# A change to a kernel

A Trainium2 kernel in Tile for eight cores. Each change is traced through the code before it is run; then its result is given, and at the end why.

## The reference

~~~python
import math
import jax, jax.numpy as jnp
from jax import lax
import numpy as np
D_MODEL = 1024
BATCH = 1
SEQ = 1024
DEPTH = 1
CHUNK = 64
HEAD_DIM = 64
POOL_WINDOWS = (2, 4, 8, 16)
POOL_WIDTH = D_MODEL // 4
POOL_GROUP = POOL_WIDTH // len(POOL_WINDOWS)
DSA_WIDTH = 3 * D_MODEL // 8
DSA_HEADS = DSA_WIDTH // HEAD_DIM
FOX_WIDTH = 3 * D_MODEL // 8
FOX_HEADS = FOX_WIDTH // HEAD_DIM
MIX_WIDTH = POOL_WIDTH + DSA_WIDTH + FOX_WIDTH
IDX_HEADS = 8
IDX_DIM = 32
DSA_TOPK_MAX = 256
DSA_QBLOCK = 32
FOX_QBLOCK = 128
RMS_EPS = 1e-6
IN_SIZES = (
    POOL_WIDTH, POOL_WIDTH,
    DSA_WIDTH, DSA_WIDTH, DSA_WIDTH, DSA_WIDTH,
    IDX_HEADS * IDX_DIM, IDX_DIM, IDX_HEADS,
    FOX_WIDTH, FOX_WIDTH, FOX_WIDTH, FOX_WIDTH,
    FOX_HEADS,
)
IN_COLS = 2 * POOL_WIDTH + 4 * DSA_WIDTH + IDX_HEADS * IDX_DIM + IDX_DIM + IDX_HEADS + 4 * FOX_WIDTH + FOX_HEADS
kernel_name = 'hybrid_pool_dsa_fox_chunk_causal'
def rmsnorm(x, g):
    xf = x.astype(jnp.float32)
    y = xf * lax.rsqrt(jnp.mean(xf * xf, axis=-1, keepdims=True) + RMS_EPS)
    return (y * g.astype(jnp.float32)).astype(x.dtype)
def split_columns(z):
    parts = []
    off = 0
    for n in IN_SIZES:
        parts.append(z[..., off:off + n])
        off += n
    return parts
def pool_mixer(v, w_grp, scale):
    B, L, _ = v.shape
    vf = v.astype(jnp.float32)
    cs = jnp.pad(jnp.cumsum(vf, axis=1), ((0, 0), (1, 0), (0, 0)))
    t = jnp.arange(L)
    outs = []
    for gi, w in enumerate(POOL_WINDOWS):
        sl = slice(gi * POOL_GROUP, (gi + 1) * POOL_GROUP)
        c = cs[:, :, sl]
        lo = jnp.maximum(t + 1 - w, 0)
        win_sum = c[:, t + 1] - c[:, lo]
        cnt = (t + 1 - lo).astype(jnp.float32)[None, :, None]
        outs.append(win_sum / cnt - vf[:, :, sl])
    p = jnp.stack(outs, axis=2).astype(v.dtype)
    y = jnp.einsum('blgc,gcd->blgd', p, w_grp).reshape(B, L, POOL_WIDTH)
    return y * scale
def dsa_mixer(q, k, v, iq, ik, iw, topk):
    B, L, H, dh = q.shape
    n_blocks = L // DSA_QBLOCK
    key_pos = jnp.arange(L)
    sm_scale = 1.0 / math.sqrt(dh)
    gather = jax.vmap(lambda arr, idx: arr[idx])
    def block(bi):
        start = bi * DSA_QBLOCK
        qb = lax.dynamic_slice_in_dim(q, start, DSA_QBLOCK, axis=1)
        iqb = lax.dynamic_slice_in_dim(iq, start, DSA_QBLOCK, axis=1)
        iwb = lax.dynamic_slice_in_dim(iw, start, DSA_QBLOCK, axis=1)
        qpos = start + jnp.arange(DSA_QBLOCK)
        limit = (qpos // CHUNK + 1) * CHUNK
        dots = jnp.einsum('bqhd,bsd->bqhs', iqb, ik).astype(jnp.float32)
        score = jnp.einsum('bqh,bqhs->bqs', iwb.astype(jnp.float32), jax.nn.relu(dots))
        admissible = key_pos[None, None, :] < limit[None, :, None]
        score = jnp.where(admissible, score, -jnp.inf)
        _, sel = lax.top_k(score, topk)
        valid = sel < limit[None, :, None]
        kg = gather(k, sel)
        vg = gather(v, sel)
        s = jnp.einsum('bqhd,bqkhd->bqhk', qb, kg).astype(jnp.float32) * sm_scale
        s = jnp.where(valid[:, :, None, :], s, -jnp.inf)
        p = jax.nn.softmax(s, axis=-1).astype(v.dtype)
        return jnp.einsum('bqhk,bqkhd->bqhd', p, vg)
    o = lax.map(block, jnp.arange(n_blocks))
    return jnp.transpose(o, (1, 0, 2, 3, 4)).reshape(B, L, H, dh)
def fox_mixer(q, k, v, log_f):
    B, L, H, dh = q.shape
    sm_scale = 1.0 / math.sqrt(dh)
    F = jnp.transpose(jnp.cumsum(log_f, axis=1), (0, 2, 1))
    outs = []
    for bi in range(L // FOX_QBLOCK):
        s0 = bi * FOX_QBLOCK
        e = s0 + FOX_QBLOCK
        s = jnp.einsum('bqhd,bkhd->bhqk', q[:, s0:e], k[:, :e]).astype(jnp.float32) * sm_scale
        s = s + F[:, :, s0:e, None] - F[:, :, None, :e]
        mask = jnp.arange(s0, e)[:, None] >= jnp.arange(e)[None, :]
        s = jnp.where(mask[None, None], s, -jnp.inf)
        p = jax.nn.softmax(s, axis=-1).astype(v.dtype)
        outs.append(jnp.einsum('bhqk,bkhd->bqhd', p, v[:, :e]))
    return jnp.concatenate(outs, axis=1)
def setup_float32(seed: int = 0) -> dict:
    key = jax.random.key(0)
    ks = jax.random.split(key, 9)
    x = jax.random.normal(ks[0], (BATCH, SEQ, D_MODEL), jnp.float32)
    w_in = jax.random.normal(ks[1], (DEPTH, D_MODEL, IN_COLS), jnp.float32) * D_MODEL ** -0.5
    norm_g = 1.0 + 0.02 * jax.random.normal(ks[2], (DEPTH, D_MODEL), jnp.float32)
    pool_w = jax.random.normal(ks[3], (DEPTH, len(POOL_WINDOWS), POOL_GROUP, POOL_GROUP), jnp.float32) * POOL_GROUP ** -0.5
    pool_scale = 1.0 + 0.1 * jax.random.normal(ks[4], (DEPTH, POOL_WIDTH), jnp.float32)
    fox_bf = 3.0 + 0.5 * jax.random.normal(ks[5], (DEPTH, FOX_HEADS), jnp.float32)
    w_out = jax.random.normal(ks[6], (DEPTH, MIX_WIDTH, D_MODEL), jnp.float32) * MIX_WIDTH ** -0.5
    final_g = 1.0 + 0.02 * jax.random.normal(ks[7], (D_MODEL,), jnp.float32)
    return {'x': x, 'w_in': w_in, 'norm_g': norm_g, 'pool_w': pool_w, 'pool_scale': pool_scale,
            'fox_bf': fox_bf, 'w_out': w_out, 'final_g': final_g}
def reference_float32(x, w_in, norm_g, pool_w, pool_scale, fox_bf, w_out, final_g):
    B, L, _ = x.shape
    topk = min(DSA_TOPK_MAX, L // 4)
    idx_w_scale = IDX_HEADS ** -0.5
    for layer in range(DEPTH):
        h = rmsnorm(x, norm_g[layer])
        z = jnp.einsum('bld,dc->blc', h, w_in[layer])
        (pv, pg, dq, dk, dv, dg, iq, ik, iw, fq, fk, fv, fg, ff) = split_columns(z)
        a_out = pool_mixer(pv, pool_w[layer], pool_scale[layer]) * jax.nn.silu(pg)
        b_o = dsa_mixer(dq.reshape(B, L, DSA_HEADS, HEAD_DIM), dk.reshape(B, L, DSA_HEADS, HEAD_DIM),
                        dv.reshape(B, L, DSA_HEADS, HEAD_DIM), iq.reshape(B, L, IDX_HEADS, IDX_DIM),
                        ik, iw * idx_w_scale, topk)
        b_out = b_o.reshape(B, L, DSA_WIDTH) * jax.nn.silu(dg)
        log_f = jax.nn.log_sigmoid(ff.astype(jnp.float32) + fox_bf[layer].astype(jnp.float32))
        c_o = fox_mixer(fq.reshape(B, L, FOX_HEADS, HEAD_DIM), fk.reshape(B, L, FOX_HEADS, HEAD_DIM),
                        fv.reshape(B, L, FOX_HEADS, HEAD_DIM), log_f)
        c_out = c_o.reshape(B, L, FOX_WIDTH) * jax.nn.silu(fg)
        mixed = jnp.concatenate([a_out, b_out, c_out], axis=-1)
        x = x + jnp.einsum('blc,cd->bld', mixed, w_out[layer])
    return rmsnorm(x, final_g)
_drawn_inputs = setup_float32
def setup_float32(seed=0):
    import zlib
    import numpy as np
    out = dict(_drawn_inputs(seed))
    spreads = {}
    factors = {'norm_g': 5.933, 'fox_bf': 4.402, 'final_g': 2.861}
    for name, (base, spread) in spreads.items():
        noise = np.random.default_rng([zlib.crc32(name.encode()), seed]).standard_normal(out[name].shape)
        drawn = base * np.exp(spread * noise) if base else spread * noise
        out[name] = __import__('jax').numpy.asarray(drawn.astype(out[name].dtype))
    for name, factor in factors.items():
        out[name] = (out[name] * factor).astype(out[name].dtype)
    return out
def setup_inputs():
    return {k: jnp.asarray(v).astype(jnp.bfloat16) for k, v in setup_float32(0).items()}
def reference(**inputs):
    out = reference_float32(**{k: v.astype(jnp.float32) for k, v in inputs.items()})
    return jax.tree.map(lambda v: v.astype(jnp.bfloat16), out)
~~~

## The kernel

This version passes the check below. Parts that the changes do not touch are left out, as marked.

~~~python
import contextlib
import numpy as np
from concourse import mybir
import concourse.bass as bass
from concourse.libnrt import PhysicalAddress, get_dma_mask_from_physical, logical_to_physical_core_id
F32 = mybir.dt.float32
F16 = mybir.dt.float16
BF = mybir.dt.bfloat16
ALU = mybir.AluOpType
ACT = mybir.ActivationFunctionType
GROUPS = [list(range(8))]
NITER = 9
NEG = -30000.0
def input_shard_spec():
    return {}
def _consts():
    p = np.arange(128)
    g, i = p // 16, p % 16
    lim = np.zeros((8, 128, 8), np.float32)
    pool = np.zeros((8, 128, 8, 128), np.float16)
    for c in range(8):
# ... lines 22 to 24 left out
        lim[c, :, 0] = pos
        lim[c, :, 1] = n
        lim[c, :, 2] = 1024.0 / n2
# ... lines 28 to 32 left out
        lim[c, :, 3] = 1 - 1024.0 / n2
        lim[c, :, 2] = 1024.0 / n2 * (hi - lo) ** 2
        lim[c, :, 5] = -1024.0 / n2
        lim[c, :, 6] = -lo / (hi - lo)
        lim[c, :, 7] = np.where(n > 256, 3e38, -1e29)
        hpos = 128 * g + 16 * ((c + 7) % 8) + i
        for wi, wd in enumerate((2, 4, 8, 16)):
# ... lines 40 to 49 left out
    cst = np.zeros((128, 408), np.float32)
    q2 = np.arange(128)
    cst[:, 0:128] = np.eye(128)
    cst[:, 128:256] = (q2[:, None] % 16 == (np.arange(128) // 8)[None, :])
    cst[:, 256:384] = (q2[:, None] <= q2[None, :])
    cst[:, 384:392] = (q2[:, None] // 16 == np.arange(8)[None, :])
    cst[:, 392:408] = (q2[:, None] // 8 == np.arange(16)[None, :])
    return lim, pool, cst
def kernel(tc, ins, outs):
    nc = tc.nc
    x, w_in, norm_g, pool_w = ins["x"], ins["w_in"], ins["norm_g"], ins["pool_w"]
    pool_scale, fox_bf, w_out, final_g = ins["pool_scale"], ins["fox_bf"], ins["w_out"], ins["final_g"]
    out = outs[0]
    lim_t, pool_t, cst_t = _consts()
    lim_d = nc.inline_tensor(lim_t, name="limtab")
    pool_d = nc.inline_tensor(pool_t, name="pooltab")
# ... lines 66 to 71 stand in the diff
        sb = es.enter_context(tc.sbuf_pool(name="sb", bufs=1))
        wk = es.enter_context(tc.sbuf_pool(name="wk", bufs=2))
        ps = es.enter_context(tc.psum_pool(name="ps", bufs=2))
        es.enter_context(tc.manual_schedule())
        def T(shape, dt, name, tag=None):
            if tag:
                return sb.tile(shape, dt, name=name, tag=tag)
            return sb.tile(shape, dt, name=name)
        def big():
            return ps.tile([128, 1024], F32, name="big", tag="big", bufs=3)
        def small(shape=(128, 512), dt=F32):
            return ps.tile(list(shape), dt, name="small", tag="small", bufs=2)
        mm = nc.tensor.matmul
        dma = nc.sync.dma_start
        vec, act, pl = nc.vector, nc.scalar, nc.gpsimd
        def later(inst, after):
            tc.add_manual_dep(inst.ins, after.ins.name, mybir.DependencyInfo(mybir.DependencyClass.Sync, mybir.DependencyReason.DATA), reason="later")
        def bcast(dst, src, **kw):
            with tc.collective(replica_groups=GROUPS, shared_outs=[dst], sems=1) as cc:
                o = kw.pop("view", dst)
                cc.remote_dma_broadcast_einops(o, src, remote_sem=cc.sems[0], **kw)
                cc.wait_inc(cc.sems[0], 16, acquire=[dst])
        ROWS = dict(repeat="R (g i) f -> S (R i) g f", sizes=dict(i=16))
        HV = [slice(0, 4), slice(4, 8)]
        H2 = [slice(0, 512), slice(512, 1024)]
        cst = T([128, 408], BF, "cst")
# ... lines 98 to 103 stand in the diff
        widx = T([128, 8, 296], BF, "widx", tag="s_e")
        dma(out=widx[:], in_=wv[:, :, 2048:2344])
        wff = T([128, 8, 6], BF, "wff")
        dma(out=wff[:], in_=wv[:, :, 3880:3886])
        bfB = T([128, 6], BF, "bfB")
        dma(out=bfB[:], in_=fox_bf[0:1, :].broadcast_to([128, 6]))
        wk_ = [T([128, 8, 384], BF, "wk%d" % a, tag="t_wk%d" % a) for a in range(2)]
        wv_ = [T([128, 8, 384], BF, "wv%d" % a, tag="t_wv%d" % a) for a in range(2)]
        wq_ = [T([128, 8, 384], BF, "wq%d" % a, tag="t_wq%d" % a) for a in range(2)]
        wg_ = [T([128, 8, 384], BF, "wg%d" % a) for a in range(2)]
        wp = T([128, 8, 512], BF, "wp")
# ... lines 115 to 123 stand in the diff
        def const(v, name):
            t = T([128, 1], F32, name)
            vec.memset(t[:], v)
            return t
        tiny, one1, mhalf = const(1e-20, "tiny"), const(1.0, "one1"), const(-0.5, "mhalf")
        th = const(0.5, "th")
        wrm = T([128, 512], F16, "wrm")
        vec.memset(wrm[:], 0.0)
        L = T([128, 1152], F16, "L")
        key = T([128, 1024], F32, "key", tag="s_c")
        pl.iota(key[:], pattern=[[1, 1024]], base=0, channel_multiplier=0, allow_small_or_imprecise_dtypes=True)
        key8 = T([128, 8], F32, "key8")
        pl.tensor_copy(key8[:], key[:, 0:8])
        on32 = T([128, 128], F32, "on32")
        pl.memset(on32[:], 1.0)
        on16 = T([128, 128], F16, "on16")
        pl.memset(on16[:], 1.0)
        idb = cst[:, 0:128]
        idn = T([128, 128], F16, "idn")
        pl.tensor_copy(idn[:], idb)
        id32 = T([128, 128], F32, "id32")
        pl.tensor_copy(id32[:], idb)
        sel = T([128, 24], F32, "sel")
        pl.tensor_copy(sel[:], cst[:, 384:408])
        pl.memset(L[:].bitcast(F32), 0.0)
        vos = [T([128, 6, 65], F16, "vo%d" % a) for a in range(2)]
        for a in range(2):
            pl.memset(vos[a][:, :, 64:65], 1.0)
        psc_ = ps.tile([128, 1024], F32, name="score", tag="big", bufs=3)
        def warm(n):
            for _ in range(n):
                mm(psc_[:, 0:512], wrm[:, 0:128], wrm[:], start=True, stop=True)
        warm(9)
        junkA = T([128, 1024], BF, "junkA")
        def rstd(xt, name):
            ss = T([128, 1], F32, "ss" + name)
            act.activation(out=junkA[:], in_=xt, func=ACT.Square, scale=1.0 / 32, accum_out=ss[:])
            r = T([128, 1], F32, "r" + name)
# ... lines 162 to 171 stand in the diff
        warm(2)
        xg = T([128, 8, 128], F32, "xg", tag="s_f")
        hb = T([128, 8, 128], BF, "hb")
        lb = T([128, 8, 128], BF, "lb")
        for s in HV:
            vec.tensor_tensor(out=xg[:, s, :], in0=px[:, s, :], in1=gT[:, s, None].broadcast_to([128, 4, 128]), op=ALU.mult)
        ro = rstd(xo[:], "o")
        dg = T([128, 128], F32, "dg")
        pl.tensor_scalar(out=dg[:], in0=id32[:], scalar1=ro[:], scalar2=None, op0=ALU.mult)
        for s in HV:
            act.copy(hb[:, s, :], xg[:, s, :])
            vec.tensor_tensor(out=lb[:, s, :], in0=xg[:, s, :], in1=hb[:, s, :], op=ALU.subtract)
        pl.memset(Qa[0][64:67], -1.0)
        for a in range(2):
            pl.memset(Qa[a][64:65].bitcast(F32), 0.0)
        pi = big()
        for k in range(8):
            mm(pi[:, 0:296], hb[:, k, :], widx[:, k, :], start=(k == 0), stop=False)
        prb = small()
        mm(prb[:, 0:128], on32[:], dg[:], start=True, stop=True)
        for k in range(8):
            mm(pi[:, 0:296], lb[:, k, :], widx[:, k, :], start=False, stop=(k == 7))
        warm(3)
        rB = T([128, 128], F32, "rB")
        act.copy(rB[:], prb[:, 0:128])
        hT = T([128, 8, 128], F16, "hT")
        for s in HV:
            vec.tensor_tensor(out=hT[:, s, :], in0=xg[:, s, :], in1=rB[:, None, :].broadcast_to([128, 4, 128]), op=ALU.mult)
        zi = T([128, 296], F32, "zi")
        act.activation(out=zi[:, 256:296], in_=pi[:, 256:296], func=ACT.Copy, scale=ro[:])
        ziop = act.activation(out=zi[:, 0:256], in_=pi[:, 0:256], func=ACT.Copy, scale=ro[:])
        k3 = T([128, 96], F16, "k3")
        vec.tensor_copy(k3[:, 0:32], zi[:, 256:288])
        vec.tensor_tensor(out=k3[:, 32:64], in0=zi[:, 256:288], in1=k3[:, 0:32], op=ALU.subtract)
        vec.tensor_copy(k3[:, 64:96], zi[:, 256:288])
        pk = small([96, 128], F16)
        nc.tensor.transpose(pk[:], k3[:], idn[:])
        k3T = T([96, 128], F16, "k3T")
# ... lines 210 to 217 stand in the diff
        iqv = zi[:, 0:256].rearrange("p (h d) -> p h d", h=8)
        q3 = T([128, 8, 96], F16, "q3")
        act.copy(q3[:, :, 32:64], iqv)
        vec.tensor_copy(q3[:, :, 0:32], iqv)
        vec.tensor_tensor(out=q3[:, :, 64:96], in0=iqv, in1=q3[:, :, 0:32], op=ALU.subtract)
        A = T([128, 16, 8], F32, "A")
        pl.tensor_tensor(
            out=A[:], in0=cst[:, 128:256].rearrange("p (q h) -> p q h", h=8),
            in1=zi[:, None, 288:296].broadcast_to([128, 16, 8]), op=ALU.mult)
        u = T([128, 6], F32, "u")
        vec.tensor_tensor(out=u[:], in0=pff[:, 0:6], in1=bfB[:], op=ALU.add)
        ua = T([128, 6], F32, "ua")
        act.activation(out=ua[:], in_=u[:], func=ACT.Abs)
        act.activation(out=ua[:], in_=ua[:], func=ACT.Exp, scale=-1.0)
        act.activation(out=ua[:], in_=ua[:], func=ACT.Ln, bias=one1[:])
        lf = T([128, 6], F32, "lf")
        lfop = vec.scalar_tensor_tensor(out=lf[:], in0=u[:], scalar=0.0, in1=ua[:], op0=ALU.min, op1=ALU.subtract)
        lfg = T([128, 8, 6], F32, "lfg")
        bcast(lfg[:], lf[:], **ROWS)
        def proj_T(w3, pt, ts=range(3)):
            for t in ts:
                for k in range(8):
                    mm(pt[:, 128 * t:128 * t + 128], w3[:, k, 128 * t:128 * t + 128], hT[:, k, :], start=(k == 0), stop=(k == 7))
        def k_evac(a, pt):
            kT = T([64, 16, 6, 8], F16, "kT%d" % a)
            v = pt[:, 0:384].rearrange("p (t g i) -> p t g i", t=3, i=16)
            d = kT[:].rearrange("p i (t two) g -> p two t g i", two=2)
            act.copy(d[:, 0], v[0:64])
            op = act.copy(d[:, 1], v[64:128])
            bcast(Kg[a][0:64], kT[:].rearrange("p i h g -> p (i h g)"), view=Kg[a][0:64].rearrange("p (r i) h g -> p r (i h g)", r=8), repeat="R p f -> S p R f")
            return op
        def v_mm(a, pv):
            for k in range(8):
                mm(pv[:, 0:384], hT[:, k, :], wv_[a][:, k, :], start=(k == 0), stop=(k == 7))
        def v_evac(a, pv):
            op = act.copy(vos[a][:, :, 0:64], pv[:, 0:384].rearrange("p (h d) -> p h d", d=64))
            bcast(Vg[a][:], vos[a][:].rearrange("p h d -> p (h d)"), **ROWS)
            return op
        def q_evac(a, pt, on_act):
            v = pt[:, 0:384].rearrange("p (t q) -> p t q", q=128)
            d = Qa[a][0:64].rearrange("p (t two) q -> p two t q", two=2)
            for j in range(2):
                if on_act:
                    act.activation(out=d[:, j], in_=v[64 * j:64 * j + 64], func=ACT.Copy, scale=0.125)
                else:
                    vec.tensor_scalar(out=d[:, j], in0=v[64 * j:64 * j + 64], scalar1=0.125, scalar2=None, op0=ALU.mult)
        pkq = big()
        proj_T(wk_[0], pkq[:, 0:512], ts=[0, 1])
        pq = small([96, 8, 128], F16)
        for h in range(8):
            nc.tensor.transpose(pq[:, h, :], q3[:, h, :], idn[:])
        plw = small()
        mm(plw[:, 0:8], A[:].rearrange("p q h -> p (q h)"), sel[:, 0:8], start=True, stop=True)
        proj_T(wk_[0], pkq[:, 0:512], ts=[2])
        iqT = T([96, 128, 8], F16, "iqT", tag="t_iqT")
        act.copy(iqT[:, 64:128, :].rearrange("p q h -> p h q"), pq[:, :, 64:128])
        vec.tensor_copy(iqT[:, 0:64, :].rearrange("p q h -> p h q"), pq[:, :, 0:64])
        iwc = T([128, 8], F32, "iwc")
        vec.tensor_copy(iwc[:], plw[:, 0:8])
        vec.tensor_tensor(
# ... lines 278 to 287 stand in the diff
        l16 = T([128, 2, 48], F16, "l16")
        lgv = lfg[:].rearrange("p g h -> p (g h)")
        pl.tensor_copy(l16[:, 0], lgv)
        pl.tensor_tensor(out=l16[:, 1], in0=lgv, in1=l16[:, 0], op=ALU.subtract)
        maskC = T([128, 1024], F16, "maskC")
        Rs = {}
        pds = {}
        def dots(g):
            n = 128 * (g + 1)
            pd = big() if g >= 4 else small()
            for h0 in range(0, n, 512):
                m = min(512, n - h0)
                rhs = ikg[:].rearrange("p r (g i) -> p g r i", i=16)[:, h0 // 128:(h0 + m) // 128]
                mm(pd[:, h0:h0 + m], iqT[:, 16 * g:16 * g + 16, :].rearrange("p q h -> p (q h)"), rhs, start=True, stop=True)
            pds[g] = pd
        def relu(g):
# ... lines 304 to 308 left out
            if g % 2 == 1:
                act.activation(out=R[:, 0:n], in_=pds[g][:, 0:n], func=ACT.Relu)
# ... lines 311 to 313 left out
        def score(g):
            n = 128 * (g + 1)
            for h0 in range(0, n, 512):
                m = min(512, n - h0)
                mm(psc_[:, h0:h0 + m], L[:, 128 * g:128 * g + 128], Rs[g][:, h0:h0 + m], start=(g == 7), stop=(g == (0 if h0 == 0 else 4)))
        def dr(*gs):
            for g in gs:
# ... lines 321 to 359 stand in the diff
        vec.bn_aggr(out=mv[:], in_=bst[:])
        vec.scalar_tensor_tensor(out=m2[:], in0=mv[:, 0:1], scalar=lim[:, 3:4], in1=mv[:, 0:1], op0=ALU.mult, op1=ALU.mult)
        vec.scalar_tensor_tensor(out=va[:], in0=m2[:], scalar=mv[:, 1:2], in1=tiny[:], op0=ALU.add, op1=ALU.max)
        vec.tensor_scalar(out=va[:], in0=va[:], scalar1=lim[:, 2:3], scalar2=None, op0=ALU.mult)
        vec.tensor_scalar(out=nb[:], in0=mv[:, 0:1], scalar1=lim[:, 5:6], scalar2=None, op0=ALU.mult)
# ... lines 365 to 388 stand in the diff
        nm16 = T([128, 12], F16, "nm16")
        junkS = T([128, 1024], BF, "junkS")
        junk16 = T([128, 1024], F16, "junk16")
        def max_S(a, h, mask=None):
            pS = big()
            kk = 67 if a == 0 else 64
            for hf in range(2):
                rhs = Kg[a][0:kk, :, h, 4 * hf:4 * hf + 4].rearrange("p m g -> p g m")
                mm(pS[:, 512 * hf:512 * hf + 512], Qa[a][0:kk, h, :], rhs, start=True, stop=mask is None)
                if mask is not None:
                    mm(pS[:, 512 * hf:512 * hf + 512], idn[:], mask[:, 512 * hf:512 * hf + 512], start=False, stop=True)
            return pS
        S16s = {}
        def fox_S(h):
            pS = max_S(0, h, maskC)
            S16s[h] = wk.tile([128, 1024], F16, name="S16", tag="R", bufs=3)
            return act.copy(S16s[h][:], pS[:])
        def fox_max(h):
            vec.tensor_scalar(out=junk16[:], in0=S16s[h][:], scalar1=1.0, scalar2=-60000.0, op0=ALU.mult, op1=ALU.max, accum_out=mx[:, h:h + 1])
        def dsa_max(h, pS):
            vec.tensor_tensor_reduce(out=junkS[:], in0=pS[:], in1=maskD[:], op0=ALU.add, op1=ALU.max, scale=1.0, scalar=-1e30, accum_out=mx[:, 6 + h:7 + h])
            vec.tensor_scalar(out=nm16[:, 6 + h:7 + h], in0=mx[:, 6 + h:7 + h], scalar1=-1.0, scalar2=None, op0=ALU.mult)
        def negmax(a, h0, n, pm):
            j0 = 6 * a + h0
            for j in range(n):
                mm(pm[64:65, 128 * j:128 * j + 128], nm16[:, j0 + j:j0 + j + 1], idn[:], start=True, stop=True)
            act.copy(Qa[a][64:65, h0:h0 + n, :], pm[64:65, 0:128 * n].rearrange("p (h q) -> p h q", q=128))
        def att_S(a, h, mask, pS):
            kk = 67 if a == 0 else 65
            for kb in range(8):
# ... lines 419 to 421 left out
                mm(pS[:, o:o + w], Kg[a][0:kk, :, h, kb], Qa[a][0:kk, h, q0:128], start=True, stop=False)
                m1 = min(128, 16 * (kb + 1)) if a == 0 else 128
                mm(pS[:, o:o + m1 - q0], mask[:, 128 * kb:128 * kb + 128], idn[:, q0:m1], start=False, stop=True)
        cnt = [0]
        def att_E(pS):
            pt = PTs[cnt[0] % 3]
            cnt[0] += 1
            act.activation(out=pt[:, 0:4, :], in_=pS[:, 0:512].rearrange("p (k q) -> p k q", q=128), func=ACT.Exp)
            act.activation(out=pt[:, 4:8, 64:128], in_=pS[:, 512:768].rearrange("p (k q) -> p k q", q=64), func=ACT.Exp)
            return pt
        def att_V(a, h, pt, po):
            for kb in range(8):
                mm(po[:, 65 * h:65 * h + 65], pt[:, kb, :], Vg[a][:, kb, 65 * h:65 * h + 65], start=(kb == 0), stop=(kb == 7))
        def att_fin(po, c0):
            rv = T([128, 6], F32, "rv%d" % c0)
            pv = po[:, 0:390].rearrange("p (h e) -> p h e", e=65)
            vec.reciprocal(rv[:, :, None], pv[:, :, 64:65])
            o = T([128, 6, 64], F16, "o%d" % c0)
            vec.tensor_tensor(out=o[:], in0=pv[:, :, 0:64], in1=rv[:, :, None].broadcast_to([128, 6, 64]), op=ALU.mult)
            return o
        def gate(o, c0, eng):
            eng.tensor_tensor(out=mixed[:, c0:c0 + 384], in0=o[:].rearrange("p h d -> p (h d)"), in1=G[:, c0:c0 + 384], op=ALU.mult)
        def silu(pz, c0, n):
            gt = wk.tile([128, 768], F32, name="gt", tag="gt", bufs=1)
            gh = wk.tile([128, 768], F16, name="gh", tag="gh", bufs=1)
            act.activation(out=gh[:, 0:n], in_=pz, func=ACT.Copy, scale=0.5)
            act.activation(out=gt[:, 0:n], in_=pz, func=ACT.Tanh, scale=0.5)
            pl.tensor_tensor(out=gt[:, 0:n], in0=gt[:, 0:n], in1=gh[:, 0:n], op=ALU.mult)
            pl.tensor_tensor(out=G[:, c0:c0 + n], in0=gt[:, 0:n], in1=gh[:, 0:n], op=ALU.add)
        def gates():
            pgz = big()
            for (o0, n0, wt) in ((0, 384, lambda k: wg_[0][:, k, :]), (384, 128, lambda k: wg_[1][:, k, 0:128]), (512, 256, lambda k: wg_[1][:, k, 128:384])):
                for k in range(8):
                    mm(pgz[:, o0:o0 + n0], hT[:, k, :], wt(k), start=(k == 0), stop=(k == 7))
            silu(pgz[:, 0:768], 256, 768)
        def pool_1():
            ppv = small()
            for k in range(8):
                mm(ppv[:], hT[:, k, :], wp[:, k, :], start=(k == 0), stop=(k == 7))
            pvs = T([128, 256], F16, "pvs")
            pvop = act.copy(pvs[:], ppv[:, 0:256])
            pvg = T([128, 8, 256], F16, "pvg")
            bcast(pvg[:], pvs[:], repeat="R p f -> S p R f")
            silu(ppv[:, 256:512], 0, 256)
# ... lines 466 to 483 stand in the diff
            return [wo0[:, 0], wo0[:, 1], wo2[:, 0], wo2[:, 1], wo2[:, 2], wo5[:, 0], wo5[:, 1], wo5[:, 2]]
        cn = T([128, 1], F32, "cn")
        ta = T([128, 1], F32, "ta")
        pts = {}
        poF = None
        def fox_neg(h0):
            vec.tensor_scalar(out=nm16[:, h0:h0 + 3], in0=mx[:, h0:h0 + 3], scalar1=-1.0, scalar2=None, op0=ALU.mult)
            negmax(0, h0, 3, small())
        def fox_att(h):
# ... lines 493 to 498 stand in the diff
            vec.tensor_scalar(out=junk16[:], in0=u16[:], scalar1=th[:], scalar2=0.0, op0=ALU.is_ge, op1=ALU.add, accum_out=cn[:])
# ... lines 500 to 550 stand in the diff
        rj = T([128, 1], F32, "rj")
        vec.tensor_scalar(out=rj[:], in0=cn[:], scalar1=-1.0, scalar2=255.0, op0=ALU.mult, op1=ALU.add)
        vec.tensor_scalar(out=rj[:], in0=rj[:], scalar1=7.0, scalar2=0.0, op0=ALU.min, op1=ALU.max)
        m8 = T([128, 8], F32, "m8")
        vec.max(out=m8[:], in_=w2[:])
        vec.tensor_scalar(out=oh[:], in0=key8[:], scalar1=rj[:], scalar2=None, op0=ALU.is_equal)
        tau = T([128, 1], F32, "tau")
        oj = T([128, 8], F32, "oj")
        vec.tensor_tensor_reduce(out=oj[:], in0=oh[:], in1=m8[:], op0=ALU.mult, op1=ALU.add, scale=1.0, scalar=0.0, accum_out=tau[:])
        vec.tensor_scalar(out=tau[:], in0=tau[:], scalar1=-1e29, scalar2=lim[:, 7:8], op0=ALU.max, op1=ALU.min)
        maskD = T([128, 1024], F16, "maskD")
        vec.tensor_scalar(out=maskD[:], in0=sc[:], scalar1=tau[:], scalar2=NEG, op0=ALU.is_lt, op1=ALU.mult)
        mT = T([128, 8, 128], F16, "mT", tag="t_iqT")
        def mix_T(k0, k1):
            pt = small([128, 8, 128], F16)
            for k in range(k0, k1):
                nc.tensor.transpose(pt[:, k, :], mixed[:, 128 * k:128 * k + 128], idn[:])
            act.copy(mT[:, k0:k1, :], pt[:, k0:k1, :])
        def out_mm(py2, k0, k1):
# ... lines 570 to 640 stand in the diff
~~~

## The check

Each version is built for the chip and then run in the instruction-level simulator with its race detector on. The run must end, and the outputs must be finite and agree with the reference within bounds. A version can fail by a data race, a semaphore race, a deadlock, NaN or inf, wrong values, a read of memory that it has not written, or a refusal by the build. The simulator fills memory that was never written with NaN and refuses most reads of bytes that still belong to an earlier tile. Tile gives a tile its slot at its first write; tiles of one tag take their slots in the order in which the code first writes them, while other ready work may be reordered; a deadlock over slots is found when the kernel is built.

## Change 1, to the kernel above

~~~diff
--- before.py
+++ after.py
@@ -66,6 +66,7 @@
     one_d = nc.inline_tensor(np.ones((1, 6144), np.float16), name="onetab")
     cst_d = nc.inline_tensor(cst_t.astype(mybir.dt.np(BF)), name="csttab")
     pid = nc.sync.partition_id()
+    pida = nc.scalar.partition_id()
     wv = w_in[0].rearrange("(k p) c -> p k c", p=128)
     ENG = mybir.EngineType
     with contextlib.ExitStack() as es:
@@ -98,6 +99,8 @@
         act.dma_start(out=cst[:], in_=cst_d[:, :])
         g8 = T([8, 128], BF, "g8")
         act.dma_start(out=g8[:], in_=norm_g[0].rearrange("(k p) -> k p", k=8))
+        lim = T([128, 8], F32, "lim")
+        act.dma_start(out=lim[:], in_=lim_d[bass.ds(pida, 1), :, :].rearrange("o p t -> (o p) t"))
         act.preload_act_table_set("natural_log_exp_and_others")
         xo = T([128, 1024], BF, "xo")
         dma(out=xo[:], in_=x[0].rearrange("(g c i) d -> c g i d", g=8, c=8)[bass.ds(pid, 1), :, :, :].rearrange("o g i d -> (o g) i d"))
@@ -115,9 +118,7 @@
         Qa = [T([67, 6, 128], F16, "QaF"), T([65, 6, 128], F16, "QaD")]
         Kg = [T([67, 128, 6, 8], F16, "KgF", tag="t_kg"), T([65, 128, 6, 8], F16, "KgD")]
         Vg = [T([128, 8, 390], F16, "VgF"), T([128, 8, 390], F16, "VgD")]
-        lim = T([128, 8], F32, "lim")
         dma(out=wk_[0][:], in_=wv[:, :, 2728:3112])
-        dma(out=lim[:], in_=lim_d[bass.ds(pid, 1), :, :].rearrange("o p t -> (o p) t"))
         dma(out=wq_[0][:], in_=wv[:, :, 2344:2728])
         for a in range(2):
             dma(out=Kg[a][64:65].rearrange("o m h g -> o (m h g)"), in_=one_d[:, :])
@@ -162,10 +163,13 @@
             pl.tensor_scalar(out=ss[:], in0=ss[:], scalar1=1e-6, scalar2=None, op0=ALU.add)
             pl.tensor_tensor(out=r[:], in0=ss[:], in1=mhalf[:], op=ALU.pow)
             return r
+        addm = T([128, 1024], F32, "addm")
+        vec.tensor_scalar(out=addm[:], in0=key[:], scalar1=lim[:, 1:2], scalar2=-1e30, op0=ALU.is_ge, op1=ALU.mult)
+        vec.scalar_tensor_tensor(out=addm[:], in0=key[:], scalar=-1e-6, in1=addm[:], op0=ALU.mult, op1=ALU.add)
         gT = T([128, 8], F32, "gT")
         pg = small([128, 8], BF)
         nc.tensor.transpose(pg[:], g8[:], cst[0:8, 0:8])
-        vec.tensor_copy(gT[:], pg[:])
+        act.copy(gT[:], pg[:])
         px = small([128, 8, 128], BF)
         for k in range(8):
             nc.tensor.transpose(px[:, k, :], xo[:, 128 * k:128 * k + 128], idb)
@@ -210,8 +214,7 @@
         k3op = vec.tensor_copy(k3T[:], pk[:])
         ikg = T([96, 8, 128], F16, "ikg")
         bcast(ikg[:], k3T[:], repeat="R p f -> S p R f")
-        later(dma(out=wv_[0][:], in_=wv[:, :, 3112:3496]), ziop)
-        later(dma(out=wk_[1][:], in_=wv[:, :, 896:1280]), k3op)
+        later(dma(out=wv_[0][:], in_=wv[:, :, 3112:3496]), k3op)
         pff = small()
         for k in range(8):
             mm(pff[:, 0:6], hT[:, k, :], wff[:, k, :], start=(k == 0), stop=(k == 7))
@@ -278,10 +281,6 @@
             out=L[:].rearrange("p (g c) -> p g c", c=144)[:, :, 0:16],
             in0=sel[:, None, 8:24].broadcast_to([128, 8, 16]), in1=iwc[:, :, None].broadcast_to([128, 8, 16]), op=ALU.mult)
         k0op = k_evac(0, pkq[:, 0:512])
-        proj_T(wq_[0], pkq[:, 512:1024])
-        q_evac(0, pkq[:, 512:1024], False)
-        addm = T([128, 1024], F32, "addm")
-        vec.tensor_scalar(out=addm[:], in0=key[:], scalar1=lim[:, 1:2], scalar2=-1e30, op0=ALU.is_ge, op1=ALU.mult)
         PTs = [T([128, 8, 128], F16, "PT%d" % j) for j in range(3)]
         for t in PTs:
             pl.memset(t[:, 4:8, 0:64], 0.0)
@@ -321,39 +320,43 @@
                 dots(g)
             for g in gs:
                 relu(g)
-        pv0 = big()
-        v_mm(0, pv0)
-        v0op = v_evac(0, pv0)
-        warm(1)
         dr(7, 6, 3, 2)
         score(7)
         dr(5)
         score(6)
         dr(4)
+        pf = small()
+        for j in range(2):
+            mm(pf[:, 0:48], cst[:, 256:384], l16[:, j, :], start=(j == 0), stop=False)
+        for j in range(2):
+            for g in range(7):
+                mm(pf[:, 6 * g + 6:48], on16[:], l16[:, j, None, 6 * g:6 * g + 6].broadcast_to([128, 7 - g, 6]), start=False, stop=(j == 1 and g == 6))
         score(3)
         dr(1)
+        Fc = T([128, 48], F32, "Fc")
+        F16t = T([128, 2, 48], F16, "F16t")
+        vec.tensor_copy(Fc[:].rearrange("p (h g) -> p h g", h=6), pf[:, 0:48].rearrange("p (g h) -> p h g", h=6))
+        vec.tensor_copy(F16t[:, 0, :], Fc[:])
+        fop = vec.tensor_tensor(out=F16t[:, 1, :], in0=Fc[:], in1=F16t[:, 0, :], op=ALU.subtract)
+        for a in range(2):
+            dma(out=Kg[0][65 + a:66 + a].rearrange("o m h g -> o m (h g)"), in_=F16t[:, a, :])
+        dma(out=wk_[1][:], in_=wv[:, :, 896:1280])
+        dma(out=wv_[1][:], in_=wv[:, :, 1280:1664])
         score(2)
         dr(0)
         score(5)
         score(4)
         score(1)
         score(0)
-        pf = small()
-        first = True
-        for j in range(2):
-            mm(pf[:, 0:48], cst[:, 256:384], l16[:, j, :], start=first, stop=False)
-            first = False
-        for j in range(2):
-            for g in range(7):
-                mm(pf[:, 6 * g + 6:48], on16[:], l16[:, j, None, 6 * g:6 * g + 6].broadcast_to([128, 7 - g, 6]), start=False, stop=(j == 1 and g == 6))
+        pq0 = small()
+        proj_T(wq_[0], pq0)
+        pv0 = small()
+        v_mm(0, pv0)
         bst = T([128, 2, 6], F32, "bst")
         mv = T([128, 2], F32, "mv")
         sc = T([128, 1024], F32, "sc", tag="s_d")
         u16 = T([128, 1024], F16, "u16")
         m2, va, rs, nb = (T([128, 1], F32, n) for n in ("m2", "va", "rs", "nb"))
-        Fc = T([128, 48], F32, "Fc")
-        F16t = T([128, 2, 48], F16, "F16t")
-        vec.scalar_tensor_tensor(out=addm[:], in0=key[:], scalar=-1e-6, in1=addm[:], op0=ALU.mult, op1=ALU.add)
         vec.bn_stats(out=bst[:, 1, :], in_=psc_[:, 512:1024])
         vec.tensor_tensor(out=sc[:, 512:1024], in0=psc_[:, 512:1024], in1=addm[:, 512:1024], op=ALU.add)
         vec.bn_stats(out=bst[:, 0, :], in_=psc_[:, 0:512])
@@ -365,24 +368,16 @@
         pl.tensor_tensor(out=rs[:], in0=va[:], in1=mhalf[:], op=ALU.pow)
         pl.tensor_scalar(out=nb[:], in0=rs[:], scalar1=nb[:], scalar2=lim[:, 6:7], op0=ALU.mult, op1=ALU.add)
         vec.tensor_tensor(out=sc[:, 0:512], in0=psc_[:, 0:512], in1=addm[:, 0:512], op=ALU.add)
-        for s in (H2[1], H2[0]):
-            act.activation(out=u16[:, s], in_=sc[:, s], func=ACT.Relu, scale=rs[:], bias=nb[:])
-        vec.tensor_copy(Fc[:].rearrange("p (h g) -> p h g", h=6), pf[:, 0:48].rearrange("p (g h) -> p h g", h=6))
-        vec.tensor_copy(F16t[:, 0, :], Fc[:])
-        fop = vec.tensor_tensor(out=F16t[:, 1, :], in0=Fc[:], in1=F16t[:, 0, :], op=ALU.subtract)
-        for a in range(2):
-            dma(out=Kg[0][65 + a:66 + a].rearrange("o m h g -> o m (h g)"), in_=F16t[:, a, :])
-        mop = vec.tensor_scalar(out=maskC[:], in0=key[:], scalar1=lim[:, 0:1], scalar2=NEG, op0=ALU.is_gt, op1=ALU.mult)
+        maskC_op = vec.tensor_scalar(out=maskC[:], in0=key[:], scalar1=lim[:, 0:1], scalar2=NEG, op0=ALU.is_gt, op1=ALU.mult)
+        q_evac(0, pq0, True)
+        v0op = v_evac(0, pv0)
         act.preload_act_table_set("exp_and_others")
+        later(dma(out=wg_[1][:], in_=wv[:, :, 3496:3880]), v0op)
+        dma(out=wg_[0][:], in_=wv[:, :, 1664:2048])
         ptab = T([128, 8, 128], F16, "ptab")
         pw = T([64, 4, 64], BF, "pw")
         psc = T([64, 256], BF, "psc")
         gF = T([128, 1024], BF, "gF")
-        later(dma(out=wv_[1][:], in_=wv[:, :, 1280:1664]), k0op)
-        later(dma(out=wg_[1][:], in_=wv[:, :, 3496:3880]), v0op)
-        dma(out=wg_[0][:], in_=wv[:, :, 1664:2048])
-        dma(out=wp[:], in_=wv[:, :, 0:512])
-        dma(out=wq_[1][:], in_=wv[:, :, 512:896])
         mixed = T([128, 1024], F16, "mixed")
         G = T([128, 1024], F16, "G")
         mx = T([128, 12], F32, "mx")
@@ -466,18 +461,15 @@
             pvh = T([128, 256], F16, "pvh")
             hbk = (pid + 7) % 8
             dma(out=pvh[:], in_=pvg[:, bass.ds(hbk, 1), :].rearrange("p o f -> p (o f)"))
-            dma(out=ptab[:], in_=pool_d[bass.ds(pid, 1), :, :, :].rearrange("o p s t -> (o p) s t"))
-            dma(out=pw[:], in_=pool_w[0].rearrange("g c d -> c g d"))
-            dma(out=psc[:], in_=pool_scale[0:1, :].broadcast_to([64, 256]))
             pws = T([64, 256], F16, "pws")
             pl.tensor_tensor(out=pws[:], in0=pw[:].rearrange("p g d -> p (g d)"), in1=psc[:], op=ALU.mult)
-            return pvs, pvh, pws, pvop
-        def load_out(after):
+            return pvs, pvh, pws
+        def load_out():
             wo5 = T([128, 3, 1024], BF, "wo5", tag="t_wk0")
             wo0 = T([128, 2, 1024], BF, "wo0", tag="t_wq0")
             wo2 = T([128, 3, 1024], BF, "wo2", tag="t_wv0")
             wov = w_out[0].rearrange("(k p) c -> p k c", p=128)
-            later(dma(out=wo5[:], in_=wov[:, 5:8]), after)
+            dma(out=wo5[:], in_=wov[:, 5:8])
             dma(out=wo0[:], in_=wov[:, 0:2])
             dma(out=wo2[:], in_=wov[:, 2:5])
             dma(out=gF[:], in_=final_g[:].rearrange("(o d) -> o d", o=1).broadcast_to([128, 1024]))
@@ -493,6 +485,14 @@
             pS = big()
             att_S(0, h, maskC, pS)
             pts[h] = att_E(pS)
+        fox_S(0)
+        fox_S(1)
+        act.activation(out=u16[:], in_=sc[:], func=ACT.Relu, scale=rs[:], bias=nb[:])
+        pk1 = small()
+        proj_T(wk_[1], pk1)
+        k1op = k_evac(1, pk1)
+        later(dma(out=wq_[1][:], in_=wv[:, :, 512:896]), k1op)
+        fox_S(2)
         w = 0.5
         for it in range(NITER):
             w *= 0.5
@@ -500,51 +500,50 @@
             vec.tensor_scalar(out=ta[:], in0=cn[:], scalar1=256.0, scalar2=2 * w, op0=ALU.is_ge, op1=ALU.mult)
             step, op = (w, ALU.subtract) if it < NITER - 1 else (2.0 ** -11, ALU.add)
             vec.scalar_tensor_tensor(out=th[:], in0=ta[:], scalar=step, in1=th[:], op0=op, op1=ALU.add)
+            if it <= 5:
+                fox_max(it)
             if it == 0:
-                fox_S(0)
-                fox_S(1)
-                pk1 = small()
-                proj_T(wk_[1], pk1)
-                k_evac(1, pk1)
-                fox_S(2)
+                fox_S(3)
                 pv1 = small()
                 v_mm(1, pv1)
-                v_evac(1, pv1)
-            if 1 <= it <= 6:
-                fox_max(it - 1)
+                v1op = v_evac(1, pv1)
+                later(dma(out=wp[:], in_=wv[:, :, 0:512]), v1op)
+                dma(out=ptab[:], in_=pool_d[bass.ds(pid, 1), :, :, :].rearrange("o p s t -> (o p) s t"))
+                dma(out=pw[:], in_=pool_w[0].rearrange("g c d -> c g d"))
+                dma(out=psc[:], in_=pool_scale[0:1, :].broadcast_to([64, 256]))
             if it == 1:
-                fox_S(3)
-                gates()
+                fox_S(4)
             if it == 2:
-                fox_S(4)
-                pvs, pvh, pws, pvop = pool_1()
-                wo = load_out(pvop)
-            if it == 3:
                 fox_S(5)
                 fox_neg(0)
                 fox_att(0)
-            if it == 4:
+            if it == 3:
                 fox_att(1)
                 poF = small()
                 att_V(0, 0, pts[0], poF)
-            if it == 5:
+            if it == 4:
+                gates()
                 fox_att(2)
                 att_V(0, 1, pts[1], poF)
-            if it == 6:
+            if it == 5:
                 fox_neg(3)
                 fox_att(3)
                 att_V(0, 2, pts[2], poF)
-            if it == 7:
+            if it == 6:
                 pq1 = small()
                 proj_T(wq_[1], pq1)
                 q_evac(1, pq1, True)
+                fox_att(4)
+                att_V(0, 3, pts[3], poF)
+            if it == 7:
+                fox_att(5)
+                att_V(0, 4, pts[4], poF)
         c16 = T([128, 1024], F16, "c16")
         vec.tensor_scalar(out=c16[:], in0=u16[:], scalar1=th[:], scalar2=0.0, op0=ALU.is_ge, op1=ALU.add, accum_out=cn[:])
-        for h in (4, 5):
-            fox_att(h)
-            att_V(0, h - 1, pts[h - 1], poF)
+        pvs, pvh, pws = pool_1()
+        wo = load_out()
+        att_V(0, 5, pts[5], poF)
         pM = {h: max_S(1, h) for h in range(2)}
-        att_V(0, 5, pts[5], poF)
         w2 = T([128, 1024], F32, "w2", tag="s_c")
         vec.scalar_tensor_tensor(out=w2[:], in0=c16[:], scalar=-1e30, in1=sc[:], op0=ALU.mult, op1=ALU.add)
         oh = T([128, 8], F32, "oh")
@@ -570,71 +569,91 @@
             for hf in range(2):
                 for k in range(k0, k1):
                     mm(py2[:, 512 * hf:512 * hf + 512], mT[:, k, :], wo[k][:, 512 * hf:512 * hf + 512], start=False, stop=(k == 4))
+        def fill(pS, n):
+            for _ in range(n):
+                mm(pS[:, 0:512], wrm[:, 0:128], wrm[:], start=True, stop=True)
+        poD = small()
+        oD = T([128, 6, 64], F16, "oD")
+        rvD = T([128, 6], F32, "rvD")
+        def dsa_fin(h0, h1):
+            pv = poD[:, 65 * h0:65 * h1].rearrange("p (h e) -> p h e", e=65)
+            vec.reciprocal(rvD[:, h0:h1, None], pv[:, :, 64:65])
+            vec.tensor_tensor(out=oD[:, h0:h1], in0=pv[:, :, 0:64], in1=rvD[:, h0:h1, None].broadcast_to([128, h1 - h0, 64]), op=ALU.mult)
+            vec.tensor_tensor(out=mixed[:, 256 + 64 * h0:256 + 64 * h1], in0=oD[:, h0:h1].rearrange("p h d -> p (h d)"), in1=G[:, 256 + 64 * h0:256 + 64 * h1], op=ALU.mult)
         dsa_max(0, pM[0])
         oF = att_fin(poF, 640)
         gate(oF, 640, pl)
-        ya = T([128, 2, 8, 512], BF, "ya", tag="t_kg")
+        ya = T([128, 2, 7, 512], BF, "ya", tag="t_kg")
         pl.memset(ya[:].rearrange("p a r d -> p (a r d)").bitcast(F32), 0.0)
         dsa_max(1, pM[1])
-        poD = small()
         pts = {}
         for h in range(6):
             pS = big()
+            fill(pS, 6 if h == 0 else 1)
             negmax(1, h, 1, pS[:, 896:1024])
             att_S(1, h, maskD, pS)
             pts[h] = att_E(pS)
+            if h >= 1:
+                att_V(1, h - 1, pts[h - 1], poD)
             if h + 2 < 6:
                 pM[h + 2] = max_S(1, h + 2)
                 dsa_max(h + 2, pM[h + 2])
-            if h >= 1:
-                att_V(1, h - 1, pts[h - 1], poD)
-            if h == 1:
+            if h == 0:
                 ppT = small()
                 for w in range(4):
                     mm(ppT[0:64, 128 * w:128 * w + 128], pvs[:, 64 * w:64 * w + 64], ptab[:, w, :], start=True, stop=False)
                     mm(ppT[0:64, 128 * w:128 * w + 128], pvh[:, 64 * w:64 * w + 64], ptab[:, 4 + w, :], start=False, stop=True)
                 pT = T([64, 512], F16, "pT")
                 act.copy(pT[:], ppT[0:64, :])
-            if h == 2:
+            if h == 1:
                 py = small()
                 for w in range(4):
                     mm(py[:, 64 * w:64 * w + 64], pT[:, 128 * w:128 * w + 128], pws[:, 64 * w:64 * w + 64], start=True, stop=True)
                 vec.tensor_tensor(out=mixed[:, 0:256], in0=py[:, 0:256], in1=G[:, 0:256], op=ALU.mult)
+            if h == 2:
+                mix_T(5, 8)
             if h == 3:
-                mix_T(5, 8)
+                mix_T(0, 2)
             if h == 4:
-                mix_T(0, 2)
                 py2 = big()
                 for hf in range(2):
                     mm(py2[:, 512 * hf:512 * hf + 512], idn[:], xo[:, 512 * hf:512 * hf + 512], start=True, stop=False)
                 out_mm(py2, 5, 8)
+                dsa_fin(0, 4)
         out_mm(py2, 0, 2)
+        mix_T(2, 4)
         att_V(1, 5, pts[5], poD)
-        gate(att_fin(poD, 256), 256, vec)
-        warm_t = small()
-        for _ in range(3):
-            mm(warm_t[:], wrm[:, 0:128], wrm[:], start=True, stop=True)
-        mix_T(2, 5)
-        out_mm(py2, 2, 5)
-        ry = rstd(py2[:], "y")
+        dsa_fin(4, 6)
+        out_mm(py2, 2, 4)
+        mix_T(4, 5)
+        out_mm(py2, 4, 5)
+        ss2 = T([128, 2], F32, "ss2")
+        ry = T([128, 1], F32, "ry")
+        for i, c in enumerate(H2):
+            act.activation(out=junkA[:, c], in_=py2[:, c], func=ACT.Square, scale=1.0 / 32, accum_out=ss2[:, i:i + 1])
         y = T([128, 1024], F32, "y", tag="s_e")
         yo = T([128, 1024], BF, "yo")
-        for s in H2:
-            vec.tensor_tensor(out=y[:, s], in0=py2[:, s], in1=gF[:, s], op=ALU.mult)
-        for s in H2:
-            vec.tensor_scalar(out=yo[:, s], in0=y[:, s], scalar1=ry[:], scalar2=None, op0=ALU.mult)
+        for c in H2:
+            vec.tensor_tensor(out=y[:, c], in0=py2[:, c], in1=gF[:, c], op=ALU.mult)
+        pl.tensor_scalar(out=ry[:], in0=ss2[:, 1:2], scalar1=ss2[:, 0:1], scalar2=1e-6, op0=ALU.add, op1=ALU.add)
+        pl.tensor_tensor(out=ry[:], in0=ry[:], in1=mhalf[:], op=ALU.pow)
+        for c in H2:
+            vec.tensor_scalar(out=yo[:, c], in0=y[:, c], scalar1=ry[:], scalar2=None, op0=ALU.mult)
         with tc.collective(replica_groups=GROUPS, shared_outs=[ya[:]], sems=2) as cc:
             for arm in tc.SwitchCoreId([ENG.Pool]):
                 rank = arm.logical % 8
                 chip = [logical_to_physical_core_id(arm.logical - rank + r, arm.node_id_4) for r in range(8)]
                 masks = [get_dma_mask_from_physical(c, chip[0]) for c in chip]
                 pa = PhysicalAddress.from_phys(chip[0], node_id=arm.node_id_4)
-                for a in range(2):
-                    cc.remote_dma(ya[:, a, rank, :], yo[:, H2[a]], remote_sem=cc.sems[a], pid=pa.pnc, routing_id=pa.rid, dma_engine_mask=masks[rank])
+                for a in range(2) if rank else ():
+                    cc.remote_dma(ya[:, a, rank - 1, :], yo[:, H2[a]], remote_sem=cc.sems[a], pid=pa.pnc, routing_id=pa.rid, dma_engine_mask=masks[rank])
                 if rank == 0:
+                    cc.wait_entry_barrier(synchronizes=[ya[:]])
                     for a in range(2):
-                        cc.wait_inc(cc.sems[a], sum(bin(m).count("1") for m in masks), acquire=[ya[:, a]])
+                        cc.wait_inc(cc.sems[a], sum(bin(m).count("1") for m in masks[1:]), acquire=[ya[:, a]])
+        ov = out[0].rearrange("(g c i) d -> c g i d", g=8, c=8)
+        dma(out=ov[0], in_=yo[:])
         for a in range(2):
-            for c in range(8):
+            for c in range(1, 8):
                 eng = nc.sync if c % 2 == 0 else nc.scalar
-                eng.dma_start(out=out[0].rearrange("(g c i) d -> c g i d", g=8, c=8)[c][:, :, H2[a]], in_=ya[:, a, c, :])
+                eng.dma_start(out=ov[c][:, :, H2[a]], in_=ya[:, a, c - 1, :])
~~~

### Trace

1. Hunks, in order.
 - `pida` is added. `lim` and its load move to the ACT queue. The mask term `addm` is built early, and `gT` is copied by ACT.
 - `wv_[0]` now waits on `k3op`. `wk_[1]` and `wv_[1]` load mid-score. `proj_T(wq_[0])` leaves `pkq` for `pq0` (small).
 - `pv0` goes from big to small and later. `pf`, `Fc`, `F16t` move between the scores. `u16` becomes one activation.
 - `wg_`, `wq_[1]`, `wp`, `ptab`, `pw`, `psc` loads move. `pool_1` and `load_out` go after the loop. `fox_S`, `fox_max`, `fox_att` shift by trips.
 - The tail gets `fill`, `dsa_fin` in two parts, split `mix_T`/`out_mm`, `ss2`, a 7-row `ya`, no self-send on rank 0, and `dma(out=ov[0], in_=yo[:])`.

2. Who writes `lim` and `key` before `addm`? `lim` is loaded on ACT with `bass.ds(pida, 1)`, a register from the same engine. `key` comes from the `pl.iota` printed above `warm(9)`. Both producers precede in code, so Tile orders them. The `key*-1e-6` term keeps its form. `key` is last read by `maskC_op`, and `w2` (tag `s_c`) is first written after the loop. `act.copy(gT[:], pg[:])` reads bf16 PSUM into SBUF fp32; the Trainium skill allows ScalarE reads of PSUM of any dtype at an element-aligned address.

3. Can PSUM slots lock in the scores? Big has 3 slots, one held by `psc_`; small has 2. `dots(7)`, `dots(6)` take the other big slots; `dots(3)`, `dots(2)` take both small ones. The tag and depth of the R tiles are in left-out lines. Under the depth of 3 printed for tag "R", `relu(2)` needs `score(7)`, `relu(5)` needs `score(6)`, and `relu(4)` needs `score(3)`. `pf` takes the slot of `dots(3)`, whose relu needs no later score. `dots(1)` takes the slot of `dots(2)` once `relu(2)` has run, after `score(7)`. `relu(1)` needs `score(2)`, which sits on PE before `dots(0)`. `dots(0)` takes the slot of `pf` or `dots(1)`. Under that depth `relu(0)` needs `score(5)`, which stands behind `dots(0)` on PE, but `dots(0)` does not need `relu(0)`. No cycle arises there.

4. After the scores, `pq0` and `pv0` need both small slots. Their predecessors end with `relu(0)`, `relu(1)` and the `Fc` copy, all queued earlier. ACT then runs `q_evac(0, pq0, True)` and `v_evac(0, pv0)`, freeing both before `pk1`. `proj_T` writes three groups of 128 columns in turn in one bank, each complete before the next clears bits, so the sums hold.

5. Does `pf` keep its accumulation? `start=(j == 0)` is true only on the first matmul, over columns 0:48, and every later one is `start=False`. The last has j=1, g=6 and `stop`. Nothing else opens a group in that bank, since `score(3)` comes after the block and writes `psc_`.

6. Loads waiting on the sync queue: `wk_[1]` and `wv_[1]` precede `wg_[1]` (after `v0op`), `wq_[1]` (after `k1op`), and `wp` (after `v1op`). `k1op` needs `wk_[1]`, earlier on the queue; `v1op` needs `wv_[1]`, also earlier. `gates()` reads `wg_` at trip 4, `pq1` reads `wq_[1]` at trip 6, and `pool_1` reads `wp`, `pw`, `psc` after the loop. Each write stands ahead of its read in code. `wo5`, `wo0`, `wo2` reuse `t_wk0`, `t_wq0`, `t_wv0`, whose readers all stand before the loop.

7. Bisection trips. `S16` has three buffers: `fox_S(0)`, `(1)`, `(2)` fill them. Trip 0 does `fox_max(0)` then `fox_S(3)`; trip 1 `fox_max(1)`, `fox_S(4)`; trip 2 `fox_max(2)`, `fox_S(5)`, and `fox_neg(0)` finds `mx[0:3]` complete. Trip 5 does `fox_max(5)` before `fox_neg(3)`. `fox_att(4)` and `(5)` run at trips 6 and 7; trip 8 adds none. `att_V(0, 5)` follows the loop. `PTs` rotates by three, and `att_V(0, h-3)` always precedes the reuse of its buffer.

8. `u16` is written by ACT after `fox_S(1)`, from `sc`, `rs` and `nb`. `fox_S(0)` and `fox_S(1)` need big slots, of which two are free even while `psc_` lives. The Vector count in trip 0 reads `u16` afterwards, so it is not read unwritten. Small at trip 3 onward: `poF` keeps one, while `fox_neg(3)`, `pq1` and `ppv` pass through the other, each freed by ACT.

9. Tail small slots in order of first write: `ppT` (h=0), `poD` (h=1, at `att_V(1, 0)`), `py` (h=1), then `mix_T` tiles. `poF` is freed by `att_fin`, queued before the loop; `ppv` by `silu`. With `poD` resident, the second slot passes from `ppT` to `py`, then `mix_T(5, 8)`, `(0, 2)`, `(2, 4)`. `mix_T(4, 5)` stands after `dsa_fin(4, 6)`. No wait points forward.

10. Tail big slots: `pM[0]`, `pM[1]`, `pS`. `max_S(1, 2)` reuses the slot of `pM[0]`, freed by `dsa_max(0)`. At h=4, `pS` and `py2` are live beside the slot of `pM[5]`, whose `dsa_max` was queued at h=3; `pS` for h=5 fits. `fill` writes zeros into `pS[:, 0:512]`, and `att_S` then covers those columns with `start=True`.

11. Does `dsa_fin(0, 4)` see four finished heads? `att_V(1, 3)` is issued at h=4 before it. Its columns 0:260 give `mixed` 256:512, which `mix_T(2, 4)` reads; heads 4 and 5 give 512:640 for `mix_T(4, 5)`. Later `start=True` in the bank of `poD` clears bits, not data. PE against Vector on that bank is serialized within the tile by Tile's bank tracking. The `out_mm` order is 5-7, 0-1, 2-3, 4, so `stop=(k == 4)` is the true last.

12. Final scale: `ss2[:, 0:1]` plus `ss2[:, 1:2]` plus 1e-6 goes to the power `mhalf`, which equals the old `rstd`. Both operands are SBUF for `pl`. Python parses `for a in range(2) if rank else ():` as a conditional iterable.

13. Gather: ranks 1 to 7 write `ya[:, a, rank - 1, :]`, indices 0 to 6 of 7. The wait sums `masks[1:]`, exactly the senders left. Could a sender land before the `ya` memset on rank 0? The collective names `shared_outs=[ya[:]]`, and rank 0, no longer a sender, states `cc.wait_entry_barrier(synchronizes=[ya[:]])`. The Trainium skill does not say how that call is lowered; the printed arms are consistent. Rows c=1..7 read `c - 1`, and row 0 comes straight from `yo`. The memset covers 14336 bytes per partition, all of the smaller `ya`; `t_kg` does not grow.

14. Weighing: no fault followed on any printed line. The riskiest new access is the remote write into `ya` on rank 0 without a self-send, where the reduced count over `masks[1:]` matches the senders left. Next are the small slots around `pf`, closed by the order in step 3. The forecast is a pass, with leftover doubt on the barrier call and the unseen R tile lines.

Verdict before the run: it passes the check (chance of passing: 82 in 100).

### Result

The version passed the check.

## Why change 1 passed

A near version produced NaN or inf:

~~~text
concourse.bass_interp.WorkerFailure: Worker process crashed during simulation: 4 (exit code 1), 5 (exit code 1), 6 (exit code 1), 8 (exit code 1)
Worker 4 raised bass_rust.NonfiniteError: u16_464 has 16384 nonfinite elements, 12.5%
(The other workers' errors are in this exception's `raised`, and on stderr.)
~~~

From that version to this one:

~~~diff
--- before.py
+++ after.py
@@ -488,6 +488,5 @@
         fox_S(0)
         fox_S(1)
-        act.activation(out=u16[:, H2[1]], in_=sc[:, H2[1]], func=ACT.Relu, scale=rs[:], bias=nb[:])
-        vec.tensor_scalar(out=u16[:, H2[0]], in0=sc[:, H2[0]], scalar1=rs[:], scalar2=nb[:], op0=ALU.mult, op1=ALU.add)
+        act.activation(out=u16[:], in_=sc[:], func=ACT.Relu, scale=rs[:], bias=nb[:])
         pk1 = small()
         proj_T(wk_[1], pk1)
~~~

`sc` holds `psc_` plus `addm`, and `addm` puts about -1e30 on every key at or beyond `lim[:, 1:2]`. `u16` is `F16`, whose largest finite value is 65504, so a plain scale and shift of those entries cannot fit. What keeps it finite is `func=ACT.Relu` in `act.activation(out=u16[:], in_=sc[:], func=ACT.Relu, scale=rs[:], bias=nb[:])`: the clamp turns every hugely negative entry into 0 before the fp16 write, and 0 fails `is_ge` against the positive `th`.

The near version kept that form only for `H2[1]`. For `H2[0]` it used `vec.tensor_scalar` with `ALU.mult` and `ALU.add`, which has no clamp. The result was `u16_464 has 16384 nonfinite elements, 12.5%`. The tile has 128 x 1024 = 131072 elements, and 16384 is 12.5% of them.

The reference's limit accounts for the number. On a core whose 16 queries per group fall in the first half of a 128 block, groups 0 to 3 admit 64, 192, 320 and 448 keys, leaving 448 + 320 + 192 + 64 = 1024 masked keys in the first 512. Times 16 rows this is 16384. The line `lim[c, :, 1] = n` is printed, but the one that computes `n` is left out, so the match of the count is likely rather than shown; the sign of the values is not printed either. The rule, that an fp16 write needs a bounded value, comes from the code and the message.

On a chip. No chip run of this version is shown, and a pass in the simulator leaves that open.

The trace in hindsight. The forecast was right. The pass rested on steps 3 to 7 for slots and loads and on steps 9 to 13 for the tail. Step 8 met the deciding line but asked only about order: "so it is not read unwritten". It never asked whether -1e30 entries of `sc` fit an fp16 `u16`, so the clamp that the near version lost went unexamined. Step 3 rested on an assumed depth for the R tiles, since those lines are left out, and step 13 left the lowering of `wait_entry_barrier` open. The pass shows that neither led to a fault in the simulator; it shows neither the depth nor the lowering.

To carry over. When a masked fp32 score with a filler such as -1e30 is written to fp16, check that the instruction clamps it (here `ACT.Relu`), above all where the same scale and bias move to an engine instruction without the clamp.
